# A change to a kernel

A Trainium2 kernel in raw Bass. Each change is traced through the code before it is run; then its result is given, and at the end why.

## The inputs

From the reference program:

~~~python
D_MODEL = 1024
BATCH = 1
SEQ = 1024
DEPTH = 1
CHUNK = 64
D_MLSTM = D_MODEL // 2
D_POOL = D_MODEL - D_MLSTM
N_HEADS = 4
HEAD_DIM = D_MLSTM // N_HEADS
CONV_WIDTH = 4
POOL_WINDOWS = (2, 4, 8, 16)
N_POOL_GROUPS = len(POOL_WINDOWS)
POOL_GROUP_DIM = D_POOL // N_POOL_GROUPS
N_EXPERT_GROUPS = 4
EXPERTS_PER_GROUP = 8
N_EXPERTS = N_EXPERT_GROUPS * EXPERTS_PER_GROUP
TOP_K = 2
D_EXPERT = D_MODEL // 2
MOE_BLOCK = 128
EPS = 1e-6
COL_U = 0
COL_V = COL_U + D_MLSTM
COL_O = COL_V + D_MLSTM
COL_I = COL_O + D_MLSTM
COL_F = COL_I + N_HEADS
COL_P = COL_F + N_HEADS
IN_COLS = COL_P + D_POOL
N_MIXERS = 3
N_HEADS_2 = 16
HEAD_DIM_2 = D_MODEL // N_HEADS_2
Q_BLOCK = 128
SG_CHUNK = 128
SG_WIDTH = D_MODEL
SG_GROUPS = 8
SG_GROUP_DIM = SG_WIDTH // SG_GROUPS
CONV_WIDTH_2 = 31
D_FF = 4 * D_MODEL
N_A = (DEPTH + 2) // N_MIXERS
N_B = (DEPTH + 1) // N_MIXERS
N_C = DEPTH // N_MIXERS
_drawn_inputs = setup_inputs
def setup_inputs(seed=0):
    out = dict(first_inputs(seed))
    for name, value in second_inputs(seed + 1).items():
        if name != "x":
            out[name + "_2"] = value
    return out
def setup_inputs(seed=0):
    import zlib
    import numpy as np
    out = dict(_drawn_inputs(seed))
    spreads = {}
    factors = {'b_igate': 200.0,
     'mlstm_norm_g': 3.845,
     'b_pool': 3.77,
     'b_router_group': 4.393,
     'b_router_expert': 4.141,
     'final_g': 2.733,
     'norm_mix_2': 7.982,
     'fox_q_norm_2': 8.0,
     'fox_k_norm_2': 8.0,
     'norm_mlp_2': 8.0}
    for name, (base, spread) in spreads.items():
        noise = np.random.default_rng([zlib.crc32(name.encode()), seed]).standard_normal(out[name].shape)
        drawn = base * np.exp(spread * noise) if base else spread * noise
        out[name] = jnp.asarray(drawn.astype(out[name].dtype))
    for name, factor in factors.items():
        out[name] = (out[name] * factor).astype(out[name].dtype)
    return out
~~~

## The kernel

This version passes the check below. Parts that the changes do not touch are left out, as marked.

~~~python
from contextlib import ExitStack
import concourse.bass as bass
from concourse import mybir
F32 = mybir.dt.float32
F32R = mybir.dt.float32r
I32 = mybir.dt.int32
U32 = mybir.dt.uint32
BF16 = mybir.dt.bfloat16
ALU = mybir.AluOpType
ACT = mybir.ActivationFunctionType
X = mybir.AxisListType.X
P = 128
S = 1024
D = 1024
TT = S // P
KT = D // P
HALF = 512
# ... lines 18 to 31 left out
MAXB = S * 2 // P + NE
HF = 16
DH = 64
PAIRS = HF // 2
FF = 4096
FB = FF // HALF
LATE = 6 * D + 2 * P
def build(nc, a, out):
    top = ExitStack()
    with top:
        def sbuf(ctx, name, shape, dt=F32):
            return ctx.enter_context(nc.sbuf_tensor(name, shape, dt))
        sems = []
        def phase(f, *more, free=True):
            def sem(name):
                sems.append(nc.alloc_semaphore(name))
                return sems[-1]
            f(nc, a, sbuf, sem, psum, bank, ident, ones, mhalf, mods, *more)
            if free:
                nc.clear_and_free_semaphores(sems)
                nc.all_engine_barrier()
                sems.clear()
        psum = top.enter_context(nc.psum_tensor("psum", [P, 8, HALF], F32))
        bank = [psum[:, i, :] for i in range(8)]
        ident = sbuf(top, "ident", [P, P])
        ones = sbuf(top, "ones", [P, P])
        mhalf = sbuf(top, "minus_half", [P, 1])
        mods = nc.dram_tensor("modulation_rows", [12, D], F32, kind="Internal").ap()
        normed_dram = nc.dram_tensor("normed_rows", [S, D], F32, kind="Internal").ap()
        moe_dram = nc.dram_tensor("expert_rows", [MAXB * P, D], F32, kind="Internal").ap()
        f_dram = nc.dram_tensor("log_forget_sums", [HF, S], F32, kind="Internal").ap()
        heads_dram = nc.dram_tensor("heads_outputs", [D, S], F32, kind="Internal").ap()
        rows_dram = (nc.dram_tensor("decay_rows", [TT, HM * P], F32, kind="Internal").ap(),
                     nc.dram_tensor("inter_rows", [TT, HM * P], F32, kind="Internal").ap(),
# ... lines 66 to 71 stand in the diff
            phase(mixer, x1_dram, normed_dram, moe_dram, rows_dram, chosen)
            late = sbuf(xs, "late_rows", [P, LATE])
            rows_i = sbuf(xs, "slot_rows", [P, 2, TT], I32)
            gate2 = sbuf(xs, "token_gates", [P, TT, 2])
            w_qkv = sbuf(xs, "w_qkv", [P, KT // 2, 3 * P])
# ... lines 77 to 88 stand in the diff
    DM = HM * P
    decay_dram, inter_dram, aprev_dram = rows_dram
    gl8, gm8, em8, oh, mem, io = chosen
    with ExitStack() as ctx:
# ... lines 93 to 99 left out
        hTh = sbuf(ctx, "mix_hT_high", [P, KT, S], F32R)
        hTl = sbuf(ctx, "mix_hT_low", [P, KT, S], F32R)
# ... lines 102 to 136 left out
        wl = [sem("x_w0"), sem("x_w1")]
        s_hi, s_lo, mm, ev, cv, pc, z, s_vt, s_vc, s_sl = [sem("x_" + n) for n in
# ... lines 139 to 145 left out
        s_ma, s_ms, s_me, s_mw = [sem("m_" + n) for n in ("acc", "sums", "row", "stored")]
# ... lines 147 to 155 left out
        r_z, r_abs, r_ln, r_ch, r_exp, r_st, r_tr, r_pk = [sem("g_" + n) for n in
            ("mask", "abs", "log", "chain", "exp", "stored", "turned", "columns")]
# ... lines 158 to 165 left out
        woh, wol = hTh, hTl
# ... lines 167 to 174 left out
        xt, xn = acc, bt
# ... lines 176 to 186 left out
        n_x1, n_sq, n_e, n_rs, n_sc, n_xn, n_tr, n_ht, n_lg, n_lc, n_gain, n_ch = [sem("norm_" + n) for n in
# ... lines 188 to 190 left out
        NT = len(tiles)
        first = {kind: [t[0] for t in tiles].index(kind) for kind in "ugpvo"}
        groups = [(0, 0), (1, 0), (0, 1), (1, 1)] + [(n, hf) for n in range(2, NT) for hf in range(2)]
# ... lines 194 to 196 left out
        quota = [8, 4, 4, 4, 4] + [7] * (NT - 5)
        until = [min(NP, sum(quota[:n + 1])) for n in range(NT)]
# ... lines 199 to 209 left out
        with nc.Block() as block:
            @block.sync
            def _(sp):
# ... lines 213 to 221 left out
                def weights(n):
                    kind, m, at = tiles[n]
                    if n >= 2:
                        sp.wait_ge(s_lo, n - 1)
                    if kind == "g":
                        for g in range(2):
                            sp.dma_start(wb[:, n % 2, :, 32 * g:32 * g + HM], w_in_pk[:, :, at + HM * g:at + HM * (g + 1)]).then_inc(wl[n % 2], 16)
                    else:
                        sp.dma_start(wb[:, n % 2], w_in_pk[:, :, at:at + P]).then_inc(wl[n % 2], 16)
# ... lines 231 to 242 left out
                def out_weights(n):
                    k = wo_ks[n]
                    sp.dma_start(wo_raw[n], a["w_out"][0, k * P:(k + 1) * P, :]).then_inc(d_wo[n], 16)
# ... lines 246 to 299 left out
                sp.wait_ge(s_lo, NT - 1)
                sp.dma_start(grow, mods[GATE_A:GATE_A + 1, :].to_broadcast([P, D])).then_inc(d_gate, 16)
# ... lines 302 to 306 left out
                sp.dma_start(shift2, mods[SHIFT_F:SHIFT_F + 1, :].to_broadcast([P, D])).then_inc(d_rows, 16)
                sp.wait_ge(s_lo, NT)
# ... lines 309 to 314 left out
                sp.dma_start(scale2, mods[SCALE_F:SCALE_F + 1, :].to_broadcast([P, D])).then_inc(d_rows, 16)
# ... lines 316 to 319 left out
                for i in range(1, TT + 2):
                    if i >= 2:
                        sp.wait_ge(n_x1, i - 1)
                        sp.dma_start(x1_dram[(i - 2) * P:(i - 1) * P, :], xt[:, i % 2, :]).then_inc(d_x1[i % 2], 16)
                    if 1 <= i < TT - 1:
                        rows(i + 1)
                    if i >= 2:
                        sp.wait_ge(n_xn, i - 1)
                        sp.dma_start(normed_dram[(i - 2) * P:(i - 1) * P, :], xn[:, i % 2, :]).then_inc(d_xn[i % 2], 16)
# ... lines 329 to 335 left out
            def _(pool):
                pool.memset(bt[:], 0.0).then_inc(z, 1)
                pool.memset(zrow[:], 0.0).then_inc(z, 1)
                pool.memset(ones[:], 1.0).then_inc(idm, 1)
                pool.memset(ident[:], 0.0).then_inc(idm, 1)
                pool.memset(mhalf[:], -0.5).then_inc(idm, 1)
# ... lines 342 to 348 left out
                for t in range(TT):
# ... lines 350 to 352 left out
                    pool.tensor_tensor(stat[:, t, 1:2], stat[:, t, 0:1], mhalf[:], ALU.pow).then_inc(s_rs, 1)
# ... lines 354 to 364 left out
                for g in range(HM):
# ... lines 366 to 376 left out
                    pool.tensor_tensor(pp[:, g, :], src, pp[:, g, :], ALU.subtract).then_inc(p_sum, 1)
# ... lines 378 to 1056 left out
def moe(nc, a, sbuf, sem, psum, bank, ident, ones, mhalf, mods, x1_dram, normed_dram, moe_dram, late, rows_i, gate2, w_qkv, idb, cm, chosen):
    gl8, gm8, em8, oh, mem, io = chosen
    with ExitStack() as ctx:
# ... lines 1060 to 1062 left out
        WE = KT * DE
# ... lines 1064 to 1070 left out
        with ExitStack() as c2:
            wh = sbuf(c2, "w_high", [P, 2, WE], F32R)
            wl = sbuf(c2, "w_low", [P, 2, WE], F32R)
            xg = sbuf(c2, "gathered", [P, 2, D])
            hTh = sbuf(c2, "block_hT_high", [P, KT, P], F32R)
            hTl = sbuf(c2, "block_hT_low", [P, KT, P], F32R)
# ... lines 1077 to 1155 left out
            with nc.Block() as block:
                @block.sync
                def _(sp):
# ... lines 1159 to 1169 left out
                    for n, row in enumerate((mods[GATE_F:GATE_F + 1, :], a["final_g"].rearrange("(o n) -> o n", o=1), a["norm_mix_2"],
                                             mods[6 + SHIFT_A:7 + SHIFT_A, :], mods[6 + SCALE_A:7 + SCALE_A, :])):
                        sp.dma_start(late[:, n * D:(n + 1) * D], row.to_broadcast([P, D])).then_inc(t_gr, 16)
# ... lines 1173 to 1196 left out
                    for g in range(3):
                        sp.dma_start(w_qkv[:, :, g * P:(g + 1) * P], w_pk[:, 0:4, g * D:g * D + P]).then_inc(t_wq, 16)
                    sp.wait_ge(t_fg, 2)
                    for t in range(2):
                        sp.dma_start(late[:, (4 + t) * D:(5 + t) * D], x1_dram[t * P:(t + 1) * P, :]).then_inc(t_x1, 16)
# ... lines 1202 to 1204 left out
                def _(pool):
# ... lines 1206 to 1237 left out
                    def evacuate(n, u, left):
# ... lines 1239 to 1241 left out
                        if left >= 2:
# ... lines 1243 to 1245 left out
                            pool.dma_start(moe_dram[bass.ds(n * P, P), :], ob[:, u, :]).then_inc(s_out[u], 16)
# ... lines 1247 to 1249 left out
                    for u in range(2):
                        pool.dma_start(moe_dram[u * P:u * P + 1, :], x1_dram[0:1, :]).then_inc(s_out[u], 16)
                    pool.wait_ge(t_gr, 80)
                    pool.tensor_tensor(late[:, 4 * D:5 * D], late[:, 4 * D:5 * D], late[:, 2 * D:3 * D], ALU.mult).then_inc(t_fg, 1)
                    cf = late[:, 6 * D:6 * D + P]
                    pool.memset(cf, 0.0).then_inc(t_cz, 1)
                    pool.tensor_copy(idb[:], ident[:]).then_inc(t_cz, 1)
# ... lines 1257 to 1260 left out
                    pool.tensor_copy(cm[:], cf).then_inc(t_cz, 1)
                    pool.wait_ge(t_fg, 1)
                    pool.tensor_tensor(late[:, 2 * D:3 * D], late[:, 2 * D:3 * D], late[:, 4 * D:5 * D], ALU.add).then_inc(t_fg, 1)
# ... lines 1264 to 1270 left out
                def _(pe):
# ... lines 1272 to 1298 left out
                    pe.transpose(bank[2][0:1, 0:P], bcol[:], ident[:]).then_inc(t_bt, 1)
# ... lines 1300 to 1342 left out
                def _(act):
                    def high_h(m):
# ... lines 1345 to 1347 left out
                        act.activation(hTh[:].rearrange("p k t -> p (k t)"), turned, ACT.Copy).then_inc(s_hh, 1)
# ... lines 1349 to 1359 left out
                    def step(n, u, left):
# ... lines 1361 to 1363 left out
                        act.activation(gTh[:], bank[4].rearrange("p (j t) -> p j t", t=P), ACT.Copy).then_inc(s_gh, 1)
# ... lines 1365 to 1376 left out
                        if left >= 1:
                            act.wait_ge(s_us, down_at(n, left) * 2 + 2)
                            act.wait_ge(s_out[u], n * 8 + (16 - 8 * u))
                            act.activation(ob[:, u, 0:HALF], bank[5], ACT.Copy)
                            act.activation(ob[:, u, HALF:D], bank[6], ACT.Copy).then_inc(s_ob, 1)
                        if left == 0:
                            act.wait_ge(s_om, n)
                            act.sem_inc(s_own2, 1)
                            act.dma_start(moe_dram[bass.ds(n * P - P, P), :], ob[:, 1 - u, :]).then_inc(s_last, 16)
                            act.wait_ge(s_ob, n + 2)
                            act.sem_inc(s_own2, 1)
                            act.dma_start(moe_dram[bass.ds(n * P, P), :], ob[:, u, :]).then_inc(s_last, 16)
# ... lines 1389 to 1391 left out
                def _(dve):
                    def low_h(m):
                        dve.wait_ge(s_hh, m + 1)
                        dve.tensor_tensor(hTl[:].rearrange("p k t -> p (k t)"), turned,
                                          hTh[:].rearrange("p k t -> p (k t)").bitcast(F32), ALU.subtract).then_inc(s_hl, 1)
# ... lines 1397 to 1405 left out
                    dve.tensor_tensor(gex[:], gl8[:, :, 0:EG], over(gm8[:, :, 0], EG), ALU.subtract).then_inc(t_go, 1)
                    dve.tensor_tensor(ed[:], em8[:, :, 1], em8[:, :, 0], ALU.subtract).then_inc(t_go, 1)
# ... lines 1408 to 1412 left out
                    link(dve.tensor_scalar(nb[:], rest[:], WHOLE, float(P), ALU.subtract, ALU.mult))
# ... lines 1414 to 1417 left out
                    link(dve.tensor_tensor(starts[:], ends[:], nb[:], ALU.subtract))
# ... lines 1419 to 1426 left out
                    link(dve.tensor_scalar(blk[:], blk[:], WHOLE, float(P), ALU.subtract, ALU.mult))
                    dve.tensor_tensor(pos[:], row[:], blk[:], ALU.subtract).then_inc(t_row, 1)
# ... lines 1429 to 1438 left out
                    dve.tensor_copy(rows_i[:], row[:]).then_inc(t_ch, 1)
# ... lines 1440 to 1446 left out
                    link(dve.reciprocal(gate2[:, :, 0], er[:]))
                    link(dve.tensor_tensor(gate2[:, :, 1], gate2[:, :, 0], ed[:], ALU.mult))
# ... lines 1449 to 1454 left out
                    def step(n, u, left):
# ... lines 1456 to 1460 left out
                        dve.tensor_tensor(gTl[:], bank[4].rearrange("p (j t) -> p j t", t=P), gTh[:].bitcast(F32), ALU.subtract).then_inc(s_gl, 1)
# ... lines 1462 to 1469 left out
                        if left == 0:
# ... lines 1471 to 1473 left out
                            dve.tensor_tensor(ob[:, u, :], psum[:, 5:7, :].rearrange("p b n -> p (b n)"), grow, ALU.mult).then_inc(s_ob, 1)
                    over_blocks(dve, step)
def split_mm(pe, out, stationary, moving, start, stop):
    (sh, sl), (mh, ml) = stationary, moving
# ... lines 1478 to 1486 stand in the diff
            W3 = 3 * P
            QUADS = TT // 2
            NG = PAIRS * 2 * QUADS
            NT = PAIRS * TT
            NB = NT // 2
            wh = sbuf(c2, "w_qkv_high", [P, KT, W3 + HF], F32R)
            wl = sbuf(c2, "w_qkv_low", [P, KT, W3 + HF], F32R)
# ... lines 1494 to 1506 left out
            F = late[:, 0:2 * S].rearrange("p (h s) -> p h s", h=2)
            pe_ = late[:, 2 * S:2 * S + 11 * P]
            po_ = late[:, 2 * S + 11 * P:2 * S + 26 * P]
            o = late[:, 2 * S + 26 * P:3 * S + 26 * P]
# ... lines 1511 to 1513 left out
            with ExitStack() as early:
                r0 = sbuf(early, "result0", [P, 2, D])
                r1 = sbuf(early, "result1", [P, 2, D])
                zr = sbuf(early, "final_rows", [P, 2, D])
                x3rd = sbuf(early, "third_rows", [P, D])
                junk = sbuf(early, "squares", [P, D])
# ... lines 1520 to 1525 left out
            final, fgain, fshift = [late[:, n * D:(n + 1) * D] for n in range(1, 4)]
            xr = (late[:, 4 * D:5 * D], late[:, 5 * D:6 * D], x3rd[:])
# ... lines 1528 to 1533 left out
            s_wf, s_wfh, s_wfl, s_lz, s_ft, s_fx, s_fa, s_fe, s_fl, s_fm, s_fs, s_fst = [sem("v_" + n) for n in
                ("wforget", "high", "low", "logits", "turned", "rows", "abs", "exp", "ln", "log_forget", "sums", "stored")]
            s_la = sem("v_last")
            turned = [psum[:, b:b + 2, :].rearrange("p b (k t) -> p (b k) t", t=P) for b in (0, 2)]
            s_gain, s_gn, s_c = sem("a_gain"), sem("a_gain_scaled"), sem("a_consts")
            s_w, s_wh, s_wl = sem("a_w_loaded"), sem("a_w_high"), sem("a_w_low")
            s_pj, s_raw, s_vh, s_vl = sem("a_projected"), sem("a_qk_rows"), sem("a_v_high"), sem("a_v_low")
# ... lines 1541 to 1547 stand in the diff
            def number(n, blocks):
                for b in range(blocks if 0 <= n < NG else 0):
                    y_block[n, b] = len(y_block)
                    z_block[n, b] = len(z_block) + len(z_batch)
            def number_batch(m):
# ... lines 1553 to 1572 left out
            with nc.Block() as block:
                @block.sync
                def _(sp):
# ... lines 1576 to 1581 left out
                    def forget(i, h):
                        if i >= 1:
                            sp.wait_ge(s_add, 16 * (i - 1) + 8 * h + 8)
                        sp.dma_start(F[:, h, :], f_dram[2 * i + h:2 * i + h + 1, :].to_broadcast([P, S])).then_inc(s_f[h], 16)
                    def residual(t):
                        if t >= 3:
                            sp.wait_ge(s_tr, t - 2)
                        sp.dma_start(xr[t % 3], x1_dram[t * P:(t + 1) * P, :]).then_inc(s_x1[t % 3], 16)
                    def forget_half(c):
                        at = slice(c * HALF, (c + 1) * HALF)
                        sp.wait_ge(s_fs, c + 1)
                        sp.dma_start(f_dram[:, at], fr[:, 1, :]).then_inc(s_fst, 16)
# ... lines 1594 to 1596 left out
                        for h in range(2):
                            sp.dma_start(F[:, h, at], f_dram[h:h + 1, at].to_broadcast([P, HALF])).then_inc(s_f[h], 16)
                    def store(t):
                        sp.wait_ge(s_xo, t + 1)
                        sp.dma_start(x2_dram[t * P:(t + 1) * P, :], zr[:, t % 2, :]).then_inc(s_xs[t % 2], 16)
# ... lines 1602 to 1628 left out
                    for i in range(PAIRS):
                        if i + 1 < PAIRS:
                            forget(i + 1, 0)
                            forget(i + 1, 1)
# ... lines 1633 to 1641 stand in the diff
                        if t >= 2:
                            pool.wait_ge(s_x2, t - 1)
                        for k, r in enumerate((r0, r1)):
                            pool.indirect_dma_start(r[:, t % 2, :], None, moe_dram,
                                                    bass.IndirectOffsetOnAxis(ap=rows_i[:, k, t:t + 1], axis=0)).then_inc(s_g[k][t % 2], 16)
                    def rstd(t):
# ... lines 1648 to 1653 left out
                        pool.tensor_tensor(stat[:, t, 2:4], stat[:, t, 0:2], mhalf[:].to_broadcast([P, 2]), ALU.pow).then_inc(s_rt, 1)
                    def root(m):
# ... lines 1656 to 1660 left out
                        pool.tensor_tensor(ss[:, m % 2, :], ss[:, m % 2, :], mhalf[:].to_broadcast([P, 8]), ALU.pow).then_inc(s_rq, 1)
                    def clear_even():
                        pool.memset(kl[0][:].bitcast(F32), 0.0).then_inc(s_c, 1)
                    def clear_odd():
                        for u in range(2):
                            pool.wait_ge(s_xs[u], 16 * (TT // 2))
                        pool.memset(kl[1][:].bitcast(F32), 0.0).then_inc(s_kz, 1)
                    gather(0)
                    gather(1)
# ... lines 1670 to 1681 stand in the diff
                    root(0)
                    rstd(5)
                    rstd(6)
                    rstd(7)
# ... lines 1686 to 1698 left out
                def _(pe):
                    def turn_rows(t):
# ... lines 1701 to 1703 left out
                        for k in range(KT):
                            ins = pe.transpose(turned[t % 2][:, k, :], xr[t % 3][:, k:D:KT], ident[:])
                        ins.then_inc(s_tr, 1)
                    def turn_forget(c):
# ... lines 1708 to 1710 left out
                        for t in range(4):
                            ins = pe.transpose(bank[7][0:HF, t * P:(t + 1) * P], lz[:, 4 * c + t, :], ident[:])
                        ins.then_inc(s_ft, 1)
                    def project(q, ks):
                        if not 0 <= q < NT:
# ... lines 1716 to 1722 left out
                        for k in ks:
# ... lines 1724 to 1728 left out
                            ins = split_mm(pe, bank[4][:, 0:cols], (hTh[:, k, at], hTl[:, k, at]), (wh[:, k, 0:cols], wl[:, k, 0:cols]), k == 0, k == KT - 1)
                            if k % 4 == 3:
                                ins.then_inc(s_pj, 1)
                    def logits(n, u):
# ... lines 1733 to 1739 left out
                        if u == 0:
                            pe.wait_ge(s_hi, z_batch[4 * i + g] + 1)
                            pe.wait_ge(s_lo, z_batch[4 * i + g] + 1)
# ... lines 1743 to 1750 left out
                        pe.matmul(bank[b + c // HALF][:, m - P:m], idb[:], cm[:], start=False, stop=True).then_inc(s_lg, 1)
                    def turn_probs(n, b):
# ... lines 1753 to 1756 left out
                        if z >= 2:
                            pe.wait_ge(s_hi, z - 1)
                            pe.wait_ge(s_lo, z - 1)
                        if b == 0:
                            pe.wait_ge(s_p, 2 * n + 2)
                        for s in (2 * b, 2 * b + 1):
                            for u in range(2):
# ... lines 1764 to 1766 left out
                                ins = pe.transpose(bank[5 + z % 2][:, at:at + P], probs(n, u)[:, s * P:(s + 1) * P], ident[:])
                        ins.then_inc(s_t, 1)
                    def weigh(n, b):
# ... lines 1770 to 1774 left out
                        if b == 0 and n >= 1:
                            pe.wait_ge(s_o, n)
                        if b == 0 and n == 0:
                            pe.wait_ge(s_fx, 2)
                        pe.wait_ge(s_lo, z_block[n, b] + 1)
# ... lines 1780 to 1788 left out
                    def turn_batch(m):
# ... lines 1790 to 1792 left out
                        if z >= 2:
                            pe.wait_ge(s_hi, z - 1)
                            pe.wait_ge(s_lo, z - 1)
# ... lines 1796 to 1960 left out
                def _(act):
                    def high_weights(m):
# ... lines 1963 to 1965 left out
                        if i >= 1:
                            act.wait_ge(s_pj, 2 * (TT * i - 1) + c + 1)
                        act.activation(wh[:, 4 * c:4 * c + 4, 0:W3], w[:], ACT.Copy).then_inc(s_wh, 1)
# ... lines 1969 to 1975 left out
                    def high_probs(n, b):
# ... lines 1977 to 1985 left out
                        act.activation(pTh[:, y % 2, 0:width], bank[5 + z % 2][:, 0:width], ACT.Copy).then_inc(s_hi, 1)
                    def copy_out(n):
# ... lines 1988 to 1991 left out
                        if g == 0 and h == 0 and i >= 1:
                            act.wait_ge(s_st, 16 * i)
# ... lines 1994 to 2233 left out
                def _(dve):
# ... lines 2235 to 2319 left out
                    def first_result(t):
# ... lines 2321 to 2323 left out
                        dve.scalar_tensor_tensor(xr[t % 3], r0[:, t % 2, :], gate2[:, t, 0:1], xr[t % 3], ALU.mult, ALU.add).then_inc(s_mg, 1)
                    def second_result(t):
                        dve.wait_ge(s_g[1][t % 2], 16 * (t // 2) + 16)
                        dve.wait_ge(s_mg, t + 1)
                        dve.scalar_tensor_tensor(xr[t % 3], r1[:, t % 2, :], gate2[:, t, 1:2], xr[t % 3], ALU.mult, ALU.add).then_inc(s_x2, 1)
# ... lines 2329 to 2333 left out
                    def low_rows(t):
                        dve.wait_ge(s_hh, t + 1)
                        dve.tensor_tensor(hTl[:, :, t * P:(t + 1) * P], turned[t % 2], hTh[:, :, t * P:(t + 1) * P].bitcast(F32), ALU.subtract).then_inc(s_hl, 1)
# ... lines 2337 to 2353 left out
                    def forget_min(c):
                        dve.wait_ge(s_fl, c + 1)
                        dve.scalar_tensor_tensor(fr[:, 0, :], fr[:, 0, :], 0.0, fr[:, 1, :], ALU.min, ALU.subtract).then_inc(s_fm, 1)
# ... lines 2357 to 2584 left out
                    for n in range(3 * QUADS, NG + QUADS, QUADS):
                        fresh = n % TT == 0 and 0 <= n and n // TT + 1 < PAIRS
# ... lines 2587 to 2630 left out
                        add_out(n + 1)
                        low_probs(n + 2, 1)
                        inverted(n + 3, 0)
                        v_low(n + 10)
                        inverted(n + 3, 1)
# ... lines 2636 to 2642 stand in the diff
    o_d = o_dram.rearrange("(k p) n -> p k n", p=P)
    w_d = a["fox_w_out_2"][0].rearrange("(k p) n -> p k n", p=P)
# ... lines 2645 to 2655 stand in the diff
            shift = sbuf(early, "n_shift", [P, D])
# ... lines 2657 to 2663 stand in the diff
        w2l = sbuf(c2, "w_mlp_out_low", [P, 2, D], F32R)
        gTh = sbuf(c2, "hiddenT_high", [P, 2, S], F32R)
        gTl = sbuf(c2, "hiddenT_low", [P, 2, S], F32R)
        rl = sbuf(c2, "relu", [P, 2, HALF])
        gf = sbuf(c2, "relu_squared", [P, 2, HALF])
        wraw = w1[:].rearrange("p k n -> p (k n)").rearrange("p (u n) -> p u n", u=2)
        oraw = xn
        o_t, w_t = (hTh, hTl), (wh, wl)
        s_lo_, s_lw_ = [sem("p_load_o0"), sem("p_load_o1")], [sem("p_load_w0"), sem("p_load_w1")]
        s_x, s_row, s_hi, s_lo, s_m, s_g, s_res = [sem("p_" + n) for n in ("x2", "rows", "high", "low", "mm", "gated", "residual")]
        n_gain, n_sq, n_e, n_rs, n_sc, n_sh, n_tr, n_hi, n_lo = [sem("n_" + n) for n in
            ("gain", "square", "eps", "rstd", "scaled", "shifted", "turned", "high", "low")]
        l1, l2, s_gr = sem("h_w1"), sem("h_w2"), sem("h_gate_row")
        s_own, s_out = sem("h_carrier"), sem("h_stored")
        s_w1h, s_w1l, s_w2s, s_w2h, s_w2l = [sem("h_" + n) for n in ("w1_high", "w1_low", "w2_scaled", "w2_high", "w2_low")]
        s_h, s_rl, s_sq, s_gh, s_gl, s_o, s_r = [sem("h_" + n) for n in ("hidden", "relu", "squared", "g_high", "g_low", "out", "residual")]
        groups = [(0, 0), (1, 0), (0, 1), (1, 1)]
        def turned(t):
            return psum[:, 4 + 2 * (t % 2):6 + 2 * (t % 2), :].rearrange("p b (k t) -> p (b k) t", t=P)
        def over_blocks(eng, body):
            with eng.Fori(0, NB // 2 - 1) as i:
                for u in range(2):
                    body(i * 2 + u, u, False)
            for u in range(2):
                body(NB - 2 + u, u, u == 1)
# ... lines 2689 to 2697 stand in the diff
                        sp.dma_start(grow[:], mods[6 + GATE_A:7 + GATE_A, :].to_broadcast([P, D])).then_inc(s_row, 16)
                        sp.dma_start(gain[:], a["norm_mlp_2"].to_broadcast([P, D])).then_inc(s_row, 16)
                        sp.dma_start(sq[:], mods[6 + SCALE_F:7 + SCALE_F, :].to_broadcast([P, D])).then_inc(s_row, 16)
                        sp.dma_start(shift[:], mods[6 + SHIFT_F:7 + SHIFT_F, :].to_broadcast([P, D])).then_inc(s_row, 16)
                sp.dma_start(x3[:], x2_dram.rearrange("(t p) n -> p t n", p=P)).then_inc(s_x, 16)
                sp.wait_ge(s_lo, 2 * KT)
                sp.dma_start(w1[:], w1_d[:, :, 0:W]).then_inc(l1, 16)
                sp.wait_ge(s_m, NO)
                sp.dma_start(w2[:], w2_d[:, 0:2, :]).then_inc(l2, 16)
                sp.dma_start(frow[:], mods[6 + GATE_F:7 + GATE_F, :].to_broadcast([P, D])).then_inc(s_gr, 16)
                def load(n, u, last):
# ... lines 2709 to 2712 left out
                    sp.dma_start(w1[:], w1_d[:, :, bass.ds(n * W + W, W)]).then_inc(l1, 16)
# ... lines 2714 to 2717 left out
                for t in range(TT):
                    sp.wait_ge(s_r, (NB - 1) * NO + 2 * t + 2 + 4)
                    sp.dma_start(out[0, t * P:(t + 1) * P, :], x3[:, t, :]).then_inc(s_out, 16)
                sp.wait_ge(s_out, 16 * TT)
            @block.gpsimd
            def _(pool):
                for t in range(TT):
# ... lines 2725 to 2727 left out
                    pool.tensor_tensor(stat[:, t, 1:2], stat[:, t, 0:1], mhalf[:], ALU.pow).then_inc(n_rs, 1)
            @block.tensor
            def _(pe):
                pe.sem_inc(s_h, 1)
                pe.sem_inc(s_o, 1)
                def mixed(j, b, k):
                    t, hf = divmod(j, 2)
                    rows, at = slice(t * P, (t + 1) * P), slice(hf * HALF, (hf + 1) * HALF)
                    return split_mm(pe, bank[b], (hTh[:, k, rows], hTl[:, k, rows]), (wh[:, k, at], wl[:, k, at]), k == 0, k == KT - 1)
                def turn_rows(t):
# ... lines 2738 to 2740 left out
                    for k in range(KT):
                        ins = pe.transpose(turned(t)[:, k, :], xn[:, t % 2, k:D:KT], ident[:])
                    ins.then_inc(n_tr, 1)
                for k in range(KT):
                    pe.wait_ge(s_lo, 2 * k + 2)
# ... lines 2746 to 2765 left out
                def products(n, u, last):
                    first = isinstance(n, int) and n == 0
                    pe.wait_ge(s_w1l, n + 2)
                    for g, (m, hf) in enumerate(groups):
# ... lines 2770 to 2775 left out
                        for k in range(KT):
                            ins = split_mm(pe, bank[g], (w1h[:, u, k, m * P:(m + 1) * P], w1l[:, u, k, m * P:(m + 1) * P]),
                                           (hTh[:, k, at], hTl[:, k, at]), k == 0, k == KT - 1)
# ... lines 2779 to 2782 left out
                    for j in range(NO):
# ... lines 2784 to 2792 left out
                        ins.then_inc(s_o, 1)
# ... lines 2794 to 2801 left out
            def _(act):
                act.sem_inc(s_rl, 4)
                def square(t):
# ... lines 2805 to 2807 left out
                    act.activation(sq[:], x3[:, t, :], ACT.Square, accum_out=stat[:, t, 0:1]).then_inc(n_sq, 1)
                def high_rows(t):
                    act.wait_ge(n_tr, t + 1)
                    act.wait_ge(s_m, 2 * t + 2)
                    act.activation(hTh[:, :, t * P:(t + 1) * P], turned(t), ACT.Copy).then_inc(n_hi, 1)
                def high1(n, u):
                    act.wait_ge(l1, n * 16 + 16)
                    act.activation(w1h[:, u], w1[:], ACT.Copy).then_inc(s_w1h, 1)
                def step(n, u, last):
                    act.wait_ge(s_w2s, n + 1)
                    act.wait_ge(s_o, n * NO + 1)
                    act.activation(w2h[:], w2[:], ACT.Copy).then_inc(s_w2h, 1)
                    for g in range(5):
# ... lines 2821 to 2823 left out
                            act.activation(rl[:, g % 2, :], bank[g], ACT.Relu).then_inc(s_rl, 1)
                        if g >= 1:
                            m, hf = groups[g - 1]
                            act.wait_ge(s_sq, n * 4 + g + 2)
                            act.activation(gTh[:, m, hf * HALF:(hf + 1) * HALF], gf[:, (g - 1) % 2, :], ACT.Copy).then_inc(s_gh, 1)
# ... lines 2829 to 2837 stand in the diff
                square(1)
                square(2)
                square(3)
                high_rows(0)
                high_rows(1)
                square(4)
# ... lines 2844 to 2856 left out
            def _(dve):
# ... lines 2858 to 2862 left out
                def add_mix(t):
                    for hf in range(2):
# ... lines 2865 to 2871 left out
                        dve.tensor_tensor(x3[:, t, at], x3[:, t, at], mix[:, j % 2, :], ALU.add).then_inc(s_res, 1)
                def scaled_rows(t):
# ... lines 2874 to 2876 left out
                    dve.scalar_tensor_tensor(xn[:, t % 2, :], x3[:, t, :], stat[:, t, 1:2], gain[:], ALU.mult, ALU.mult).then_inc(n_sc, 1)
                    dve.wait_ge(n_sc, t + 1)
                    dve.tensor_tensor(xn[:, t % 2, :], xn[:, t % 2, :], shift[:], ALU.add).then_inc(n_sh, 1)
                def low_rows(t):
                    dve.wait_ge(n_hi, t + 1)
                    dve.tensor_tensor(hTl[:, :, t * P:(t + 1) * P], turned(t), hTh[:, :, t * P:(t + 1) * P].bitcast(F32), ALU.subtract).then_inc(n_lo, 1)
                def low1(n, u):
                    dve.wait_ge(s_w1h, n + 1)
                    dve.tensor_tensor(w1l[:, u], w1[:], w1h[:, u].bitcast(F32), ALU.subtract).then_inc(s_w1l, 1)
                def step(n, u, last):
                    dve.wait_ge(l2, n * 16 + 16)
                    dve.tensor_tensor(w2[:], w2[:], frow[:].unsqueeze(1).to_broadcast([P, 2, D]), ALU.mult).then_inc(s_w2s, 1)
                    dve.wait_ge(s_w2h, n + 1)
                    dve.tensor_tensor(w2l[:], w2[:], w2h[:].bitcast(F32), ALU.subtract).then_inc(s_w2l, 1)
                    for g in range(5):
# ... lines 2892 to 2895 left out
                        if g >= 1:
                            m, hf = groups[g - 1]
                            dve.wait_ge(s_gh, n * 4 + g)
                            dve.tensor_tensor(gTl[:, m, hf * HALF:(hf + 1) * HALF], gf[:, (g - 1) % 2, :],
                                              gTh[:, m, hf * HALF:(hf + 1) * HALF].bitcast(F32), ALU.subtract).then_inc(s_gl, 1)
                    for j in range(NO):
                        t, hf = divmod(j, 2)
                        at = slice(hf * HALF, (hf + 1) * HALF)
                        if j == NO // 2 and not last:
                            low1(n + 1, 1 - u)
                        dve.wait_ge(s_o, n * NO + j + 2)
                        dve.tensor_tensor(x3[:, t, at], x3[:, t, at], bank[4 + j % 4], ALU.add).then_inc(s_r, 1)
                for k in range(KT):
                    dve.wait_ge(s_hi, 2 * k + 1)
                    dve.tensor_tensor(hTl[:, k, :], oraw[:, k % 2, :], hTh[:, k, :].bitcast(F32), ALU.subtract).then_inc(s_lo, 1)
                    dve.wait_ge(s_hi, 2 * k + 2)
                    dve.tensor_tensor(wl[:, k, :], wraw[:, k % 2, :], wh[:, k, :].bitcast(F32), ALU.subtract).then_inc(s_lo, 1)
                dve.wait_ge(s_row, 64)
                dve.scalar_tensor_tensor(gain[:], sq[:], 1.0, gain[:], ALU.add, ALU.mult).then_inc(n_gain, 1)
                dve.wait_ge(n_gain, 1)
                dve.wait_ge(s_x, 16)
                add_mix(0)
                add_mix(1)
                add_mix(2)
                add_mix(3)
# ... lines 2921 to 2958 left out
~~~

## The check

Each version is built for the chip and then run in the instruction-level simulator with its race detector on. The run must end, and the outputs must be finite and agree with the reference within bounds. A version can fail by a data race, a semaphore race, a deadlock, NaN or inf, wrong values, a read of memory that it has not written, or a refusal by the build. The simulator fills memory that was never written with NaN and refuses most reads of bytes that still belong to an earlier tile.

## Change 1, to the kernel above

~~~diff
--- before.py
+++ after.py
@@ -66,6 +66,7 @@
                      nc.dram_tensor("state_decays", [1, TT * HM], F32, kind="Internal").ap())
         x1_dram = nc.dram_tensor("first_residual", [S, D], F32, kind="Internal").ap()
         x2_dram = nc.dram_tensor("second_residual", [S, D], F32, kind="Internal").ap()
+        stored = nc.alloc_semaphore("heads_stored")
         with ExitStack() as xs:
             chosen = (sbuf(xs, "group_logits", [P, TT, 8]), sbuf(xs, "group_max", [P, TT, 8]), sbuf(xs, "expert_max", [P, TT, 8]),
                       sbuf(xs, "expert_onehot", [P, 2, TT, NE], BF16), sbuf(xs, "membership", [P, TT, NE], BF16), sbuf(xs, "iota_32", [P, NE]))
@@ -77,12 +78,15 @@
             idb = sbuf(xs, "ident_bf16", [P, P], BF16)
             cm = sbuf(xs, "causal_bf16", [P, P], BF16)
             phase(moe, x1_dram, normed_dram, moe_dram, late, rows_i, gate2, w_qkv, idb, cm, chosen)
-            phase(attention, x1_dram, moe_dram, x2_dram, f_dram, heads_dram, late, rows_i, gate2, w_qkv, idb, cm, free=False)
+            phase(attention, x1_dram, moe_dram, x2_dram, f_dram, heads_dram, late, rows_i, gate2, w_qkv, idb, cm, stored, free=False)
         with ExitStack() as xs:
             x3 = sbuf(xs, "x3", [P, TT, D])
+            frow = sbuf(xs, "mlp_gate_row", [P, D])
+            w1 = sbuf(xs, "w_mlp_in", [P, KT, 2 * P])
+            xn = sbuf(xs, "n_xn", [P, 2, D])
             hTh = sbuf(xs, "hT_high", [P, KT, S], F32R)
             hTl = sbuf(xs, "hT_low", [P, KT, S], F32R)
-            phase(fox_out_mlp, x2_dram, heads_dram, x3, hTh, hTl, out)
+            phase(fox_out_mlp, x2_dram, heads_dram, x3, frow, w1, xn, hTh, hTl, stored, out)
 def mixer(nc, a, sbuf, sem, psum, bank, ident, ones, mhalf, mods, x1_dram, normed_dram, moe_dram, rows_dram, chosen):
     w_in = a["w_in"][0]
     w_in_pk = w_in.rearrange("(p k) n -> p k n", k=KT)
@@ -1478,9 +1482,14 @@
     pe.matmul(out, sh, mh, start=start, stop=False)
     pe.matmul(out, sh, ml, start=False, stop=False)
     return pe.matmul(out, sl, mh, start=False, stop=stop)
-def attention(nc, a, sbuf, sem, psum, bank, ident, ones, mhalf, mods, x1_dram, moe_dram, x2_dram, f_dram, o_dram, late, rows_i, gate2, w, idb, cm):
+def attention(nc, a, sbuf, sem, psum, bank, ident, ones, mhalf, mods, x1_dram, moe_dram, x2_dram, f_dram, o_dram, late, rows_i, gate2, w, idb, cm, s_st):
     w_pk = a["fox_w_in_2"][0].rearrange("(p k) n -> p k n", k=KT)
+    w_out = a["fox_w_out_2"][0]
     with ExitStack() as outer:
+        with ExitStack() as ahead:
+            sbuf(ahead, "ahead_offset", [P, D // 2])
+            w_ahead = sbuf(ahead, "fox_w_out_ahead", [P, 2, D])
+            o_ahead = sbuf(ahead, "fox_out_o_ahead", [P, 2, D])
         hTh = sbuf(outer, "fox_hT_high", [P, KT, S], F32R)
         hTl = sbuf(outer, "fox_hT_low", [P, KT, S], F32R)
         with ExitStack() as c2:
@@ -1541,7 +1550,7 @@
             s_sq, s_ss, s_e, s_rq, s_qn = sem("a_square"), sem("a_sums"), sem("a_eps"), sem("a_rstd"), sem("a_qk_normed")
             s_lg, s_add, s_ex, s_rc, s_p = sem("a_logits"), sem("a_forgotten"), sem("a_exp"), sem("a_recip"), sem("a_probs")
             s_t, s_hi, s_lo, s_pv = sem("a_turned"), sem("a_turned_high"), sem("a_turned_low"), sem("a_pv")
-            s_oc, s_o, s_st = sem("a_out_copied"), sem("a_out_added"), sem("a_out_stored")
+            s_oc, s_o, s_ah = sem("a_out_copied"), sem("a_out_added"), sem("a_ahead")
             s_f = [sem("a_F0"), sem("a_F1")]
             heads = range(0, NG + QUADS, QUADS)
             z_block, z_batch, y_block = {}, {}, {}
@@ -1633,9 +1642,15 @@
                         for m in (2 * i + 5, 2 * i + 6):
                             if m < 2 * PAIRS:
                                 weights(m)
+                        if i == PAIRS - 1:
+                            sp.wait_ge(s_pj, 2 * NT)
+                            sp.wait_ge(s_st, 32)
+                            for k in range(2):
+                                sp.dma_start(o_ahead[:, k, :], o_dram[k * P:(k + 1) * P, :]).then_inc(s_ah, 16)
+                                sp.dma_start(w_ahead[:, k, :], w_out[k * P:(k + 1) * P, :]).then_inc(s_ah, 16)
                         sp.wait_ge(s_o, 8 * i + 8)
                         sp.dma_start(o_dram[i * P:(i + 1) * P, :], o[:]).then_inc(s_st, 16)
-                    sp.wait_ge(s_st, 16 * PAIRS)
+                    sp.wait_ge(s_ah, 64)
                 @block.gpsimd
                 def _(pool):
                     def gather(t):
@@ -1670,12 +1685,12 @@
                     gather(2)
                     rstd(0)
                     gather(3)
-                    clear_even()
                     rstd(1)
                     gather(4)
                     rstd(2)
                     rstd(3)
                     gather(5)
+                    clear_even()
                     gather(6)
                     rstd(4)
                     gather(7)
@@ -2636,7 +2651,7 @@
                         share(n + 3, 0)
                         low_probs(n + 2, 2)
                         share(n + 3, 1)
-def fox_out_mlp(nc, a, sbuf, sem, psum, bank, ident, ones, mhalf, mods, x2_dram, o_dram, x3, hTh, hTl, out):
+def fox_out_mlp(nc, a, sbuf, sem, psum, bank, ident, ones, mhalf, mods, x2_dram, o_dram, x3, frow, w1, xn, hTh, hTl, s_st, out):
     W = 2 * P
     NB = FF // W
     NO = 2 * TT
@@ -2645,11 +2660,9 @@
     w1_d = a["w_mlp_in_2"][0].rearrange("(p k) n -> p k n", k=KT)
     w2_d = a["w_mlp_out_2"][0].rearrange("(f p) n -> p f n", p=P)
     with ExitStack() as c2:
-        w1 = sbuf(c2, "w_mlp_in", [P, KT, W])
         with ExitStack() as early:
             wh = sbuf(early, "fox_w_out_high", [P, KT, D], F32R)
             wl = sbuf(early, "fox_w_out_low", [P, KT, D], F32R)
-            xn = sbuf(early, "n_xn", [P, 2, D])
             mix = sbuf(early, "fox_mix", [P, 2, HALF])
             grow = sbuf(early, "fox_gate_row", [P, D])
             gain = sbuf(early, "n_gain", [P, D])
@@ -2657,7 +2670,6 @@
             sq = sbuf(early, "n_sq", [P, D])
             stat = sbuf(early, "n_stat", [P, TT, 2])
         w2 = sbuf(c2, "w_mlp_out", [P, 2, D])
-        frow = sbuf(c2, "mlp_gate_row", [P, D])
         w1h = sbuf(c2, "w_mlp_in_high", [P, 2, KT, W], F32R)
         w1l = sbuf(c2, "w_mlp_in_low", [P, 2, KT, W], F32R)
         w2h = sbuf(c2, "w_mlp_out_high", [P, 2, D], F32R)
@@ -2689,9 +2701,10 @@
         with nc.Block() as block:
             @block.sync
             def _(sp):
-                for k in range(KT):
-                    if k >= 2:
-                        sp.wait_ge(s_lo, 2 * (k - 1))
+                for k in range(2, KT):
+                    sp.wait_ge(s_lo, 2 * (k - 1))
+                    if k == KT - 1:
+                        sp.wait_ge(s_st, 16 * PAIRS)
                     sp.dma_start(oraw[:, k % 2, :], o_d[:, k, :]).then_inc(s_lo_[k % 2], 16)
                     sp.dma_start(wraw[:, k % 2, :], w_d[:, k, :]).then_inc(s_lw_[k % 2], 16)
                     if k == 2:
@@ -2829,9 +2842,11 @@
                     if not last:
                         high1(n + 1, 1 - u)
                 for k in range(KT):
-                    act.wait_ge(s_lo_[k % 2], 16 * (k // 2 + 1))
+                    if k >= 2:
+                        act.wait_ge(s_lo_[k % 2], 16 * (k // 2))
                     act.activation(hTh[:, k, :], oraw[:, k % 2, :], ACT.Copy).then_inc(s_hi, 1)
-                    act.wait_ge(s_lw_[k % 2], 16 * (k // 2 + 1))
+                    if k >= 2:
+                        act.wait_ge(s_lw_[k % 2], 16 * (k // 2))
                     act.activation(wh[:, k, :], wraw[:, k % 2, :], ACT.Copy).then_inc(s_hi, 1)
                 act.wait_ge(n_gain, 1)
                 square(0)
~~~

### Trace

1. The hunks in order.
 - `build`: new semaphore `stored`, outside the `sems` list. It is passed to attention. `frow`, `w1` and `xn` move ahead of `hTh` in the second `xs`.
 - attention head: `w_out`, and a scoped `ahead` stack (2 KiB offset, `w_ahead`, `o_ahead`) released before `hTh`.
 - semaphores: `s_st` becomes the argument, and `s_ah` is new.
 - sync, last pair: waits on `s_pj` and `s_st`, then four loads. The end wait becomes `s_ah` 64.
 - pool: `clear_even` moves later.
 - fox: signature, and three allocations removed.
 - fox sync: the loop starts at k = 2, with an `s_st` wait at k = 7.
 - fox act: waits only for k >= 2, one load fewer each.

2. Do the aliases meet in bytes? Let B be the address after `mhalf`. First `xs`: the `chosen` parts are 256+256+256+1024+512+128 = 2432; `late` is 6400*4 = 25600, giving 28032; `rows_i` 64 and `gate2` 64 give 28160; `w_qkv` 4*384*4 = 6144 gives 34304; `idb` and `cm` give 34816. The offset adds 2048, so `w_ahead` starts at B+36864 and `o_ahead` at B+45056. Second `xs`: `x3` 32768 and `frow` 4096 put `w1` at B+36864; 8192 more puts `xn` at B+45056. Both pairs coincide exactly. `wraw` views `w1` as [P,2,1024], the shape of `w_ahead`; `oraw` is `xn`, the shape of `o_ahead`. All are F32.

3. Do the early loads overwrite live data? They cover B+36864 to B+53248, inside fox `hTh` (B+34816 to B+67584). Its late reader is `project`, which increments `s_pj` on k = 3 and k = 7. That makes 2 per tile and 128 over NT = 64, in agreement with `2 * (TT * i - 1) + c + 1`. The wait is `s_pj, 2 * NT` = 128, so the last read has completed. The readers in `low_rows` feed the split that the projections need and are older still.

4. Can `s_st >= 32` pass on partial increments of several stores? Store i is issued after `s_o` 8i+8. For i >= 1 that needs `copy_out`, whose act wait is `s_st, 16 * i`, exactly all the increments of stores 0 to i-1. The stores are therefore serial. At i = 7 stores 0 to 5 are complete, and at most store 6 is in flight, on rows 768 to 895. The loads read rows 0 to 255, which are complete.

5. Could sync's new waits close a cycle? At i = 7 store 6 is already issued, so `copy_out` for pair 7 can receive its 112. The `weights` and `forget` calls precede the waits and have no further pair to serve. `s_pj` reaching 128 needs nothing that sync issues afterwards. The store of pair 7 then waits for `s_o` 64. No edge returns to it.

6. Contents: `o_dram[k * P:(k + 1) * P, :]` equals `o_d[:, k, :]` under "(k p) n -> p k n", and `w_out` rows match `w_d` likewise. Four DMAs share `s_ah`, and the wait is for the full 64. The Trainium skill's DMA page warns that only the full count shows every byte has landed, and this wait asks for it. Act's unguarded k = 0, 1 reads follow the block boundary after that wait. The passing code crosses the same boundary with `x2_dram` and reused SBUF.

7. The pair 7 store is no longer awaited inside attention. Its source `o` is `late` floats 5376 to 6399, bytes B+23936 to B+28032. In fox only `x3` (B to B+32768) covers them. The `x3` load is after the k loop, and k = 7 waits for `s_st` 128, all eight stores. So the source is not overwritten early. Rows 896 to 1023 are read at k = 7, after the same wait. Rows of k = 2 to 6 were complete by act's 112.

8. Fox counts: k = 2 waits 16*(2//2) = 16, the first load on parity 0; k = 3 waits 16; k = 6 and 7 wait 48, the third load. Sync at k = 2 waits `s_lo` 2, so slot 0 of both staging buffers has been read by act and DVE. At k = 4 it waits for 6, exactly k = 2's consumption. One load per parity is in flight on each semaphore.

9. Removed allocations shift the overlay. From E = B+118784, early holds `wh` 0 to 32768, `wl` to 65536, `mix` to 69632, `grow` to 73728, `gain` to 77824, `shift` to 81920, `sq` to 86016, `stat` to 86080. The later set holds `w2` to 8192, `w1h` to 24576, `w1l` to 40960, `w2h` to 49152, `w2l` to 57344, `gTh` to 65536, `gTl` to 73728, `rl` to 77824, `gf` to 81920. New overlaps are `rl` on `gain`, `gf` on `shift` and `gTl` on `grow`.
 Can act write `rl` while DVE still scales rows 4 to 7? The first Relu is inside act's `step`, which begins with `s_w2s, n + 1`. That increment is DVE's first op of its own `step`. The placement of DVE's last row calls is in left-out lines. By the printed structure `step` belongs to the block loop after the rows, and `low_rows(7)` waits, through `n_hi` and the transposes, on the shifted row. `gTl` is written by DVE in its own later step. The `w1h` and `w1l` shifts stay within `wh` and `wl`, which every mixed product reads, so they need the same final `s_m` as before.

10. Space: the early peak is 118784+86080 = 204864, plus about 1056 for `ident`, `ones` and `mhalf`, about 205920 of about 212,800 bytes. It fits. Attention's `ahead` tensors are released before `hTh`, so they add nothing.

11. `clear_even` now sits behind `gather(5)`, which needs `s_x2` 4. Would that chain need `s_c`? The printed row chain (gather, result, rstd, turn) waits on none. Waits on `s_c` are left out; `kl[0]` is a key buffer, used after projection.

12. `stored` is in no cleared list, so its 128 carries from attention into fox; no other phase touches it. The arguments match in order at both calls.

13. Nothing followed to a failure. The riskiest access is act's unguarded read of `xn` and `w1` slots filled under other names, closed by the equal addresses and `sp.wait_ge(s_ah, 64)`. Next is the unfinished last store, closed by `s_st, 16 * PAIRS` before the `x3` load. Unseen `s_c` waits and row placement leave some doubt. The forecast is a pass.

Verdict before the run: it passes the check (chance of passing: 86 in 100).

### Result

The version read memory that it had not written, or went out of bounds.

~~~text
RuntimeError: Attempt to read data for sbuf tensor n_xn (id: 138) accessed memory that's potentially conflicting with
  - fox_out_o_ahead (line 43, 
~~~

## Trying a fix

Step 2 shows that `fox_out_o_ahead` and `n_xn` share bytes, and step 13 rests the unguarded read on those equal addresses. The message, cut after "line 43,", refutes that: the simulator ties written bytes to the tensor that wrote them. Attention's `sp.dma_start(o_ahead[:, k, :], ...)` writes B+45056 on as `fox_out_o_ahead`; in the next phase act's first activation, k = 0, reads `oraw`, which is `n_xn`, and no load of `n_xn` comes between, because the change starts sync's loop at k = 2. `wraw`, a view of `w_mlp_in`, has the same slip with `fox_w_out_ahead`, on act's next line, and DVE's `hTl` and `wl` subtractions read both again. The repair has to supply one tensor for load and read. Allocating `w1` and `xn` once in `build`, and giving both phases those handles, mends all four reads and keeps the early loads. Unused tensors hold their places in the second `xs`.

~~~diff
--- before.py
+++ after.py
@@ -79,10 +79,14 @@
             cm = sbuf(xs, "causal_bf16", [P, P], BF16)
             phase(moe, x1_dram, normed_dram, moe_dram, late, rows_i, gate2, w_qkv, idb, cm, chosen)
-            phase(attention, x1_dram, moe_dram, x2_dram, f_dram, heads_dram, late, rows_i, gate2, w_qkv, idb, cm, stored, free=False)
+            with ExitStack() as ahead:
+                sbuf(ahead, "ahead_offset", [P, D // 2])
+                w1 = sbuf(ahead, "w_mlp_in", [P, KT, 2 * P])
+                xn = sbuf(ahead, "n_xn", [P, 2, D])
+            phase(attention, x1_dram, moe_dram, x2_dram, f_dram, heads_dram, late, rows_i, gate2, w_qkv, idb, cm, stored, w1, xn, free=False)
         with ExitStack() as xs:
             x3 = sbuf(xs, "x3", [P, TT, D])
             frow = sbuf(xs, "mlp_gate_row", [P, D])
-            w1 = sbuf(xs, "w_mlp_in", [P, KT, 2 * P])
-            xn = sbuf(xs, "n_xn", [P, 2, D])
+            sbuf(xs, "w_mlp_in_space", [P, KT, 2 * P])
+            sbuf(xs, "n_xn_space", [P, 2, D])
             hTh = sbuf(xs, "hT_high", [P, KT, S], F32R)
             hTl = sbuf(xs, "hT_low", [P, KT, S], F32R)
@@ -1483,12 +1487,9 @@
     pe.matmul(out, sh, ml, start=False, stop=False)
     return pe.matmul(out, sl, mh, start=False, stop=stop)
-def attention(nc, a, sbuf, sem, psum, bank, ident, ones, mhalf, mods, x1_dram, moe_dram, x2_dram, f_dram, o_dram, late, rows_i, gate2, w, idb, cm, s_st):
+def attention(nc, a, sbuf, sem, psum, bank, ident, ones, mhalf, mods, x1_dram, moe_dram, x2_dram, f_dram, o_dram, late, rows_i, gate2, w, idb, cm, s_st, w_next, o_ahead):
     w_pk = a["fox_w_in_2"][0].rearrange("(p k) n -> p k n", k=KT)
     w_out = a["fox_w_out_2"][0]
     with ExitStack() as outer:
-        with ExitStack() as ahead:
-            sbuf(ahead, "ahead_offset", [P, D // 2])
-            w_ahead = sbuf(ahead, "fox_w_out_ahead", [P, 2, D])
-            o_ahead = sbuf(ahead, "fox_out_o_ahead", [P, 2, D])
+        w_ahead = w_next[:].rearrange("p k n -> p (k n)").rearrange("p (u n) -> p u n", u=2)
         hTh = sbuf(outer, "fox_hT_high", [P, KT, S], F32R)
         hTl = sbuf(outer, "fox_hT_low", [P, KT, S], F32R)
~~~

The early loads now write `w_mlp_in` and `n_xn`, the tensors that act and DVE read, so k = 0 and 1 meet bytes of their own tensor. The addresses stay B+36864 and B+45056, the two unused tensors reserve exactly those bytes after `x3` and `frow`, and the space total is unchanged. The handles outlive their stack, as the failing version's did already. What remains is a fault behind the first one, in the overlay or the late store. Chance of passing: 84 in 100.

The patched version passed the check.

The run confirms that one tensor for load and read ends the refusal, and no second fault showed; the patched version was not run on a chip. Addresses, loads and waits stay as they were, so it only quiets the check and gives up nothing of the change. Passing attention's tensors to fox for the k < 2 reads is another place. "On act's next line" is loose: a guarded wait, skipped at k = 0, stands between.

## Why change 1 failed

The check's own text gives the rule: most reads of bytes that still belong to an earlier tile are refused. Before the change, sync's loop ran from k = 0 and loaded `oraw` and `wraw` under their own names, and act waited for 16 on each load semaphore before its first reads.

By the code, a chip would find the intended bytes: `sp.wait_ge(s_ah, 64)` covers four loads of 16, and the Trainium skill's DMA page states that the full count means all data has landed. Only the checker objects.

The trace in hindsight. Step 2 computed the overlap correctly. The false step is 13, which took the equal addresses and the full wait to close the unguarded read. Under this check, act's read by the second name, with no write by that name before it, is refused, as most such reads are. Step 6 then compared the read with "`x2_dram` and reused SBUF". The first keeps its name across the phases, and printed fox loads such as `x3` write under their own name before reading, so neither carries data under a changed name. It was assumed without checking that contents pass from one tensor to another through a shared address. The loop `for k in range(2, KT)`, the line `oraw = xn` and the check's sentence on bytes of an earlier tile showed the failure before the run.

The patched version keeps the overlay, the late store wait and the moved `clear_even`, and it passed.

To carry over. When a change prefetches data in one phase for a tensor allocated in a later phase at the same address, check under which name each first read is made; in this simulator equal addresses and a complete wait do not transfer ownership of the bytes.
